# A change to a kernel

A Trainium2 kernel in Tile for eight cores. Each change is traced through the code before it is run; then its result is given, and at the end why.

## The inputs

From the reference program:

~~~python
D_MODEL = 1024
BATCH = 1
SEQ = 1024
DEPTH = 1
EPS = 1e-6
SSD_HEAD_DIM = 64
D_SSD = D_MODEL
SSD_HEADS = D_SSD // SSD_HEAD_DIM
SSD_GROUPS = 2
SSD_STATE = 128
CONV_K = 4
SSD_CHUNK = 128
CONV_CH = D_SSD + 2 * SSD_GROUPS * SSD_STATE
ATTN_HEAD_DIM = 64
D_ATTN = D_MODEL
ATTN_Q_HEADS = D_ATTN // ATTN_HEAD_DIM
ATTN_KV_HEADS = 2
Q_PER_KV = ATTN_Q_HEADS // ATTN_KV_HEADS
D_KV = ATTN_KV_HEADS * ATTN_HEAD_DIM
WINDOW = 128
ATTN_SCALE = ATTN_HEAD_DIM ** -0.5
D_MIX = D_SSD + D_ATTN
SPLITS = (D_SSD,
          D_SSD + CONV_CH,
          D_SSD + CONV_CH + SSD_HEADS,
          D_SSD + CONV_CH + SSD_HEADS + D_ATTN,
          D_SSD + CONV_CH + SSD_HEADS + D_ATTN + D_KV)
IN_DIM = D_SSD + CONV_CH + SSD_HEADS + D_ATTN + 2 * D_KV
MOE_GROUPS = 8
EXPERTS_PER_GROUP = 8
N_EXPERTS = MOE_GROUPS * EXPERTS_PER_GROUP
TOP_K = 2
D_FF_EXPERT = D_MODEL // 2
MOE_BLOCK = 128
kernel_name = "hymba_ssd_swa_sink_hmoe_block"
_drawn_inputs = setup_float32
def setup_float32(seed: int = 0) -> dict:
    key = jax.random.key(0)
    ks = jax.random.split(key, 20)
    f32 = jnp.float32
    nrm = lambda k, shp, sc: jax.random.normal(k, shp, f32) * sc
    dt0 = jnp.exp(jax.random.uniform(ks[5], (DEPTH, SSD_HEADS), f32)
                  * (math.log(0.1) - math.log(1e-3)) + math.log(1e-3))
    return {
        "x": nrm(ks[0], (BATCH, SEQ, D_MODEL), 1.0),
        "norm_mix": 1.0 + nrm(ks[1], (DEPTH, D_MODEL), 0.02),
        "w_in": nrm(ks[2], (DEPTH, D_MODEL, IN_DIM), D_MODEL ** -0.5),
        "conv_w": nrm(ks[3], (DEPTH, CONV_K, CONV_CH), CONV_K ** -0.5),
        "conv_b": nrm(ks[4], (DEPTH, CONV_CH), 0.02),
        "dt_bias": dt0 + jnp.log(-jnp.expm1(-dt0)),
        "a_log": jnp.log(jax.random.uniform(ks[6], (DEPTH, SSD_HEADS), f32, 1.0, 16.0)),
        "d_skip": 1.0 + nrm(ks[7], (DEPTH, SSD_HEADS), 0.02),
        "ssd_norm": 1.0 + nrm(ks[8], (DEPTH, D_SSD), 0.02),
        "attn_sinks": nrm(ks[9], (DEPTH, ATTN_Q_HEADS), 0.5),
        "attn_norm": 1.0 + nrm(ks[10], (DEPTH, D_ATTN), 0.02),
        "w_out": nrm(ks[11], (DEPTH, D_MIX, D_MODEL), D_MIX ** -0.5),
        "norm_ffn": 1.0 + nrm(ks[12], (DEPTH, D_MODEL), 0.02),
        "w_router_group": nrm(ks[13], (DEPTH, D_MODEL, MOE_GROUPS), D_MODEL ** -0.5),
        "w_router_expert": nrm(ks[14], (DEPTH, D_MODEL, N_EXPERTS), D_MODEL ** -0.5),
        "w_gate": nrm(ks[15], (DEPTH, N_EXPERTS, D_MODEL, D_FF_EXPERT), D_MODEL ** -0.5),
        "w_up": nrm(ks[16], (DEPTH, N_EXPERTS, D_MODEL, D_FF_EXPERT), D_MODEL ** -0.5),
        "w_down": nrm(ks[17], (DEPTH, N_EXPERTS, D_FF_EXPERT, D_MODEL), D_FF_EXPERT ** -0.5),
        "norm_final": 1.0 + nrm(ks[18], (D_MODEL,), 0.02),
    }
def setup_float32(seed=0):
    import zlib
    import numpy as np
    out = dict(_drawn_inputs(seed))
    spreads = {}
    factors = {'conv_b': 2.998,
     'd_skip': 5.121,
     'ssd_norm': 3.961,
     'attn_sinks': 6.396,
     'attn_norm': 3.609,
     'norm_ffn': 3.287,
     'norm_final': 2.905}
    for name, (base, spread) in spreads.items():
        noise = np.random.default_rng([zlib.crc32(name.encode()), seed]).standard_normal(out[name].shape)
        drawn = base * np.exp(spread * noise) if base else spread * noise
        out[name] = __import__('jax').numpy.asarray(drawn.astype(out[name].dtype))
    for name, factor in factors.items():
        out[name] = (out[name] * factor).astype(out[name].dtype)
    return out
def setup_inputs():
    return {k: jnp.asarray(v).astype(jnp.bfloat16) for k, v in setup_float32(0).items()}
~~~

## The kernel

This version passes the check below. Parts that the changes do not touch are left out, as marked.

~~~python
import numpy as np
import concourse.bass as bass
import concourse.tile as tile
from concourse import mybir
from concourse.kernels.custom_comms.mesh import tile_mesh_allgather_device, tile_mesh_alltoall_device
F32 = mybir.dt.float32
BF = mybir.dt.bfloat16
U32 = mybir.dt.uint32
I32 = mybir.dt.int32
AF = mybir.ActivationFunctionType
ALU = mybir.AluOpType
AX = mybir.AxisListType
GROUPS = [list(range(8))]
EPS = 1e-6
NEG = -1.0e30
NT = 3
def input_shard_spec():
    return {}
def _consts():
    i = np.arange(128)
    ident = np.eye(128)
    utri = (i[:, None] <= i[None, :]).astype(np.float64)
    ustrict = (i[:, None] < i[None, :]).astype(np.float64)
    mprev = np.where(i[None, :] > i[:, None], 0.0, NEG)
    mcur = np.where(i[None, :] <= i[:, None], 0.0, NEG)
    iota = np.broadcast_to(np.arange(64, dtype=np.float64)[None, :], (128, 64))
    return np.concatenate(
        [ident, utri, ustrict, mprev, mcur, mprev.T, mcur.T, iota], axis=1
    ).astype(np.float32)
def _sel12():
    r = np.arange(12) % 4
    m = (r[:, None] == np.arange(4)[None, :]).astype(np.float32)
    return np.ascontiguousarray(np.broadcast_to(m[:, :, None], (12, 4, 128)))
def kernel(tc, ins, outs):
    nc = tc.nc
    V, S, T, G = nc.vector, nc.scalar, nc.tensor, nc.gpsimd
# ... lines 37 to 39 left out
    hsave = nc.dram_tensor("hsave", [128, 1024], BF)
    rsave = nc.dram_tensor("rsave", [128, 64], F32)
# ... lines 42 to 44 left out
    with ExitStack() as es:
# ... lines 46 to 48 left out
        def bank(shape, dtype=F32):
            return pp.tile(shape, dtype, name="bank", tag="bank")
        mp_cm = tc.sbuf_pool(name="mp", bufs=1)
        mp = mp_cm.__enter__()
        x2 = mp.tile([128, 2, 1024], BF, name="x2")
        nc.sync.dma_start(out=x2[:, 1, :], in_=ins["x"][0, bass.ds(pid * 128, 128), :])
        nc.sync.dma_start(out=x2[:, 0, :], in_=ins["x"][0, bass.ds(((pid + 7) % 8) * 128, 128), :])
        prm = cp.tile([96, 128], BF, name="prm")
        V.memset(prm[:], 0.0)
        S.dma_start(out=prm[0:8, :], in_=ins["norm_mix"][0, :].rearrange("(t p) -> t p", p=128))
        S.dma_start(out=prm[8:56, :], in_=ins["conv_w"][0, :, :].rearrange("k (t p) -> (k t) p", p=128))
        S.dma_start(out=prm[56:68, :], in_=ins["conv_b"][0, :].rearrange("(t p) -> t p", p=128))
        cst = cp.tile([128, 960], F32, name="cst")
# ... lines 62 to 64 left out
        iota = cst[:, 896:960]
        identb = cp.tile([128, 128], BF, name="identb")
        G.memset(identb[:], 1.0)
        G.affine_select(identb[:], identb[:], [[1, 128]], ALU.is_equal, 0.0, base=0, channel_multiplier=-1)
        mhalf = cp.tile([128, 2], F32, name="mhalf")
        G.memset(mhalf[:], -0.5)
        flg = cp.tile([128, 4], F32, name="flg")
        nc.sync.dma_start(out=flg[:], in_=flag_d[bass.ds(pid, 1), :, :].rearrange("o p c -> (o p) c"))
        sm = cp.tile([128, 4, 16], BF, name="sm")
        for i, k in enumerate(("dt_bias", "a_log", "d_skip", "attn_sinks")):
            G.dma_start(out=sm[:, i, :], in_=ins[k][0, :].partition_broadcast(128))
        sel12f = cp.tile([12, 4, 128], F32, name="sel12f")
        def wtile(name):
            return wp.tile([128, 4096], BF, name=name, tag="w")
        w_in = ins["w_in"]
        def load_win(c0, n=512):
            t = wtile("win")
            v = t[:].rearrange("p (k c) -> p k c", k=8)
            nc.sync.dma_start(out=v[:, :, 0:n], in_=w_in[0, :, c0:c0 + n].rearrange("(k p) c -> p k c", p=128))
            return v
        wdt = cp.tile([128, 8, 16], BF, name="wdt")
# ... lines 86 to 103 left out
        gB = cp.tile([128, 2, 1024], BF, name="gB")
        wr = cp.tile([128, 8, 72], BF, name="wr")
        gbt = cp.tile([1, 8, 4], BF, name="gbt")
        gates = [0]
        def gate(after, before):
            n = gates[0]
            gates[0] += 1
            G.tensor_copy(gbt[:, n, :], after)
            nc.sync.dma_start(out=before[0:1, 0:4], in_=gbt[:, n, :])
# ... lines 113 to 118 left out
        We = {}
        def load_expert(n, tile_):
            j, w = eorder[n]
            src = ins[("w_gate", "w_up", "w_down")[w]][0, bass.ds(pid * 8 + j, 1), :, :].rearrange("o (k p) c -> p (o k) c", p=128)
            v = tile_[:].rearrange("p (k c) -> p k c", k=(8, 8, 4)[w])
            nc.sync.dma_start(out=v, in_=src)
            We[j, w] = v
        Wo = []
        def load_wout(i, after=None):
            t = wtile("wout")
            if after is not None:
                gate(after, t)
            v = t[:].rearrange("p (k c) -> p k c", k=4)
            nc.sync.dma_start(out=v, in_=ins["w_out"][0, 512 * i:512 * i + 512, :].rearrange("(k p) c -> p k c", p=128))
            Wo.append(v)
        def rstd_of(out, ssum, n):
            V.tensor_scalar(out, ssum, 1.0 / n, EPS, ALU.mult, ALU.add)
            G.tensor_tensor(out, out, mhalf[:, 0:out.shape[1]], ALU.pow)
        junk = mp.tile([128, 2, 1024], BF, name="junk", tag="sq")
        ssq = cp.tile([128, 2], F32, name="ssq")
        rs = cp.tile([128, 2], F32, name="rs")
        V.tensor_tensor_reduce(junk[:, 1, :], x2[:, 1, :], x2[:, 1, :], 1.0, 0.0, ALU.mult, ALU.add, ssq[:, 1:2])
        S.activation(junk[:, 0, :], x2[:, 0, :], AF.Square, accum_out=ssq[:, 0:1])
        rstd_of(rs[:], ssq[:], 1024.0)
        V.tensor_scalar(rs[:, 0:1], rs[:, 0:1], flg[:, 0:1], None, ALU.mult)
        pT = cp.tile([128, 96], F32, name="pT")
        pb = bank([128, 1024], BF)
        T.transpose(pb[:, 0:68], prm[0:68, :], identb[0:68, 0:68])
        V.tensor_copy(pT[:, 0:68], pb[:, 0:68])
        gmixT = pT[:, 0:8]
# ... lines 149 to 153 left out
        dhi = mp.tile([128, 2, 128], BF, name="dhi")
        dlo = mp.tile([128, 2, 128], BF, name="dlo")
        xhi = mp.tile([128, 8, 256], BF, name="xhi", tag="xhi")
        xlo = mp.tile([128, 8, 256], BF, name="xlo", tag="xlo")
# ... lines 158 to 170 left out
        ustrb = cp.tile([128, 128], BF, name="ustrb")
        onesf = cp.tile([128, 128], F32, name="onesf")
        G.memset(onesf[:], 1.0)
        onesb = cp.tile([128, 128], BF, name="onesb")
        G.memset(onesb[:], 1.0)
        smf = cp.tile([128, 4, 16], F32, name="smf")
        negA = cp.tile([128, 16], F32, name="negA")
        Dt = cp.tile([128, 8], F32, name="Dt")
        mask = cp.tile([128, 256], F32, name="mask")
        maskT = cp.tile([128, 2, 128], BF, name="maskT")
        sel12 = cp.tile([12, 4, 128], BF, name="sel12")
        fm = cp.tile([128, 1], F32, name="fm")
        G.tensor_scalar(fm[:], flg[:, 0:1], 1.0, -NEG, ALU.subtract, ALU.mult)
        def proj_T(ps, W, c0, lo, hi_):
            for k in range(8):
                for q, xx in enumerate((xhi, xlo)):
                    T.matmul(ps, W[:, k, c0:c0 + 128], xx[:, k, lo:hi_], start=(k == 0 and q == 0), stop=(k == 7 and q == 1))
        pd = bank([128, 512])
        for k in range(8):
            for q, xx in enumerate((xhi, xlo)):
                T.matmul(pd[:, 0:16], xx[:, k, 128:256], wdt[:, k, :], start=(k == 0 and q == 0), stop=(k == 7 and q == 1))
        G.tensor_copy(smf[:], sm[:])
        S.activation(negA[:], smf[:, 1, :], AF.Exp)
        G.tensor_scalar(negA[:], negA[:], -1.0, None, ALU.mult)
        dv = smf[:, 2, :].rearrange("p (t e) -> p t e", e=2)
        G.tensor_copy(Dt[0:64, :], dv[0:64, :, 0])
        G.tensor_copy(Dt[64:128, :], dv[64:128, :, 1])
        dts = mp.tile([128, 16], F32, name="dts")
        V.tensor_tensor(dts[:], pd[:, 0:16], smf[:, 0, :], ALU.add)
        S.activation(dts[:], dts[:], AF.Softplus)
        av = mp.tile([128, 16], F32, name="av")
        V.tensor_tensor(av[:], dts[:], negA[:], ALU.mult)
        acs = mp.tile([128, 2, 16], F32, name="acs")
        dend = mp.tile([128, 16], F32, name="dend")
        cdec = mp.tile([128, 16], F32, name="cdec")
        ddt = mp.tile([128, 16], F32, name="ddt")
        stpk = mp.tile([128, 8, 130], F32, name="stpk", tag="stpk")
        acc = mp.tile([128, 12, 128], F32, name="acc", tag="acc")
        uT = mp.tile([128, 12, 128], F32, name="uT")
        xdt = mp.tile([128, 16, 64], F32, name="xdt")
        xdd = mp.tile([128, 16, 64], F32, name="xdd", tag="xdd")
        Br = mp.tile([128, 2, 128], F32, name="Br")
        def conv_group(g3):
            pc = bank([128, 3, 131])
            for i in range(3):
                ct = g3 * 3 + i
                W = (Wxs0, Wxs1, Wbc)[ct // 4]
                proj_T(pc[:, i, :], W, (ct % 4) * 128, 125, 256)
            for i in range(3):
                ct = g3 * 3 + i
                S.activation(acc[:, ct, :], pc[:, i, 0:128], AF.Identity, bias=convb[:, ct:ct + 1], scale=convw[:, 0, ct:ct + 1])
            for kk in range(1, 4):
                for i in range(3):
                    ct = g3 * 3 + i
                    V.scalar_tensor_tensor(acc[:, ct, :], pc[:, i, kk:kk + 128], convw[:, kk, ct:ct + 1], acc[:, ct, :], ALU.mult, ALU.add)
            S.activation(uT[:, g3 * 3:g3 * 3 + 3, :], acc[:, g3 * 3:g3 * 3 + 3, :], AF.Silu)
        def xs_rows(hf):
            pt = bank([128, 512])
            for i in range(4):
                T.transpose(pt[:, i * 128:i * 128 + 128], uT[:, hf * 4 + i, :], ident)
            hs = slice(hf * 8, hf * 8 + 8)
            ptv = pt[:].rearrange("p (h c) -> p h c", c=64)
            V.tensor_tensor(xdd[:, hs, :], ptv, ddt[:, hs].unsqueeze(2).broadcast_to([128, 8, 64]), ALU.mult)
            V.tensor_tensor(xdt[:, hs, :], ptv, dts[:, hs].unsqueeze(2).broadcast_to([128, 8, 64]), ALU.mult)
        strx = mp.tile([128, 8, 130], F32, name="strx", tag="sq")
        G.tensor_scalar(mask[:, 0:128], mask0[:, 0:128], fm[:, 0:1], None, ALU.add)
        G.tensor_copy(mask[:, 128:256], mask0[:, 128:256])
        G.tensor_scalar(maskT[:, 0, :], maskT0[:, 0:128], fm[:, 0:1], None, ALU.add)
        G.tensor_copy(maskT[:, 1, :], maskT0[:, 128:256])
        G.tensor_copy(sel12[:], sel12f[:])
        G.tensor_copy(ustrb[:], ustr)
        cc1_cm = tc.collective(replica_groups=GROUPS, shared_outs=[strx[:]], sems=1)
        cc1 = cc1_cm.__enter__()
        conv_group(0)
        pa = bank([128, 512])
        T.matmul(pa[:, 0:16], utri, av[:], start=True, stop=True)
        T.matmul(pa[:, 16:32], onesf[:], av[:], start=True, stop=True)
        V.tensor_copy(acs[:].rearrange("p a b -> p (a b)"), pa[:, 0:32])
        V.tensor_tensor(dend[:], acs[:, 1, :], acs[:, 0, :], ALU.subtract)
        S.activation(dend[:], dend[:], AF.Exp)
        S.activation(cdec[:], acs[:, 1, :], AF.Exp)
        V.tensor_tensor(ddt[:], dend[:], dts[:], ALU.mult)
        V.tensor_copy(stpk[:, :, 128:130], cdec[:].rearrange("p (t e) -> p t e", e=2))
        conv_group(1)
        conv_group(2)
        xs_rows(0)
        conv_group(3)
        zs = mp.tile([128, 8, 128], F32, name="zs")
        def z_half(hf):
            pz = bank([128, 4, 128])
            for i in range(4):
                proj_T(pz[:, i, :], Wz[hf], i * 128, 128, 256)
            S.activation(zs[:, hf * 4:hf * 4 + 4, :], pz[:], AF.Silu)
        z_half(0)
        xs_rows(1)
        pt = bank([128, 512])
        for g in range(2):
            T.transpose(pt[:, g * 128:g * 128 + 128], uT[:, 8 + g, :], ident)
        S.copy(Br[:].rearrange("p a b -> p (a b)"), pt[:, 0:256])
        for g in range(2):
            pst = bank([128, 512])
            T.matmul(pst[:], Br[:, g, :], xdd[:, g * 8:g * 8 + 8, :].rearrange("p h c -> p (h c)"), start=True, stop=True)
            S.copy(stpk[:, g * 4:g * 4 + 4, 0:128], pst[:].rearrange("p (t c) -> p t c", t=4))
        cc1.remote_dma_broadcast_einops(strx[:], stpk[:], remote_sem=cc1.sems[0], rearrange="R n S c -> S n R c")
        z_half(1)
        cc1.wait_inc(cc1.sems[0], 16, acquire=[strx[:]])
        cc1_cm.__exit__(None, None, None)
        load_wout(0, strx[0:1, 0, 0:4])
        pvx = mp.tile([128, 8, 128], F32, name="pvx", tag="xdd")
        cc2_cm = tc.collective(replica_groups=GROUPS, shared_outs=[pvx[:]], sems=1)
        cc2 = cc2_cm.__enter__()
        qT = mp.tile([128, 8, 128], F32, name="qT")
        kT = mp.tile([128, 2, 256], F32, name="kT")
        vv = mp.tile([128, 2, 128], F32, name="vv")
        pk = bank([128, 2, 256])
# ... lines 286 to 288 left out
        pv = mp.tile([128, 8, 128], F32, name="pv", tag="stpk")
        V.memset(pv[:, 0, :], 0.0)
        for c in range(1, 8):
            for hh in range(2):
                cs = slice(hh * 64, hh * 64 + 64)
                V.scalar_tensor_tensor(pv[:, c, cs], pv[:, c - 1, cs], strx[:, c - 1, 128 + hh:129 + hh], strx[:, c - 1, cs], ALU.mult, ALU.add)
        cc2.remote_dma_broadcast_einops(pvx[:], pv[:], remote_sem=cc2.sems[0], rearrange="R n S c -> S n R c")
        cc2.wait_inc(cc2.sems[0], 16, acquire=[pvx[:]])
        cc2_cm.__exit__(None, None, None)
        load_wout(1, pvx[0:1, 0, 0:4])
        load_wout(2)
        load_wout(3)
        nc.sync.dma_start(out=gB[:, 0, :], in_=ins["norm_ffn"][0, :].partition_broadcast(128))
        nc.sync.dma_start(out=gB[:, 1, :], in_=ins["norm_final"][:].partition_broadcast(128))
        nc.sync.dma_start(out=wr[:, :, 0:8], in_=ins["w_router_group"][0, :, :].rearrange("(k p) c -> p k c", p=128))
        nc.sync.dma_start(out=wr[:, :, 8:72], in_=ins["w_router_expert"][0, :, :].rearrange("(k p) c -> p k c", p=128))
        for n in range(11):
            load_expert(n, wtile("we"))
# ... lines 307 to 311 left out
        mx = mp.tile([128, 16], F32, name="mx")
        ng = mp.tile([128, 16], F32, name="ng")
        den = mp.tile([128, 4, 8], F32, name="den")
        G.memset(den[:], 0.0)
        es_ = mp.tile([128, 16], F32, name="es_")
        nm3 = mp.tile([128, 4, 3, 4], BF, name="nm3")
        nmT = mp.tile([12, 4, 128], BF, name="nmT")
        def scores(q):
# ... lines 320 to 322 left out
            Pm = mp.tile([128, 4, 256], F32, name="Pm", tag="P", bufs=3)
            pj = mp.tile([128, 256], BF, name="pj")
# ... lines 325 to 339 left out
        def lse_rows(qs, qn):
            S.activation(es_[:, qs], es_[:, qs], AF.Ln)
            V.tensor_tensor(ng[:, qs], ng[:, qs], es_[:, qs], ALU.subtract)
            n4 = ng[:, qs].rearrange("p (q i) -> p q i", i=4)
            V.tensor_copy(nm3[:, qn, 0, :], n4)
            V.tensor_tensor(n4, n4, nm3[:, qn, 0, :], ALU.subtract)
            V.tensor_copy(nm3[:, qn, 1, :], n4)
            V.tensor_tensor(nm3[:, qn, 2, :], n4, nm3[:, qn, 1, :], ALU.subtract)
        cbm = mp.tile([128, 2, 128], F32, name="cbm")
        Eb = mp.tile([128, 8, 128], F32, name="Eb", tag="acc")
        def decay(q):
# ... lines 351 to 355 left out
            M = mp.tile([128, 4, 128], F32, name="M", bufs=2)
# ... lines 357 to 362 left out
        def ydiag(q, M):
            py = bank([128, 2, 128])
            for i in range(2):
                for e in range(2):
                    h = q * 4 + i * 2 + e
                    T.matmul(py[64 * e:64 * e + 64, i, :], xdt[:, h, :], M[:, 2 * i + e, :], start=True, stop=True)
            for i in range(2):
                t = q * 2 + i
                V.scalar_tensor_tensor(uT[:, t, :], uT[:, t, :], Dt[:, t:t + 1], py[:, i, :], ALU.mult, ALU.add)
        def ebc(hf):
            pe = bank([128, 4, 128])
            for i in range(4):
                t = hf * 4 + i
                for e in range(2):
                    h = 2 * t + e
                    T.matmul(pe[64 * e:64 * e + 64, i, :], av[:, h:h + 1].broadcast_to([128, 64]), utri, start=True, stop=True)
            S.activation(Eb[:, hf * 4:hf * 4 + 4, :], pe[:], AF.Exp)
        h_ = cp.tile([128, 1024], F32, name="h_")
        mhi = mp.tile([128, 16, 128], BF, name="mhi", tag="xhi")
        mlo = mp.tile([128, 16, 128], BF, name="mlo", tag="xlo")
        rr = mp.tile([128, 3], F32, name="rr")
        onec = onesf[:, 0:1]
        def sumsq_rstd(sqs, gi, n):
            pn = bank([128, 512])
            for i, a in enumerate(sqs):
                T.matmul(pn[0:1, 0:128], onec, a, start=(i == 0), stop=(i == len(sqs) - 1))
            rstd_from(pn, gi, n)
        def rstd_from(pn, gi, n):
            row = mp.tile([1, 128], F32, name="row", bufs=2)
            S.copy(row[:], pn[0:1, 0:128])
            pr = bank([128, 512])
            T.matmul(pr[:, 0:1], row[:], onesf[0:1, 0:1], start=True, stop=True)
            V.tensor_scalar(rr[:, gi:gi + 1], pr[:, 0:1], 1.0 / n, EPS, ALU.mult, ALU.add)
            G.tensor_tensor(rr[:, gi:gi + 1], rr[:, gi:gi + 1], mhalf[:, 0:1], ALU.pow)
        def wout(ts, gi):
            for c in range(2):
                ph = bank([128, 512])
                for n, k in enumerate(ts):
                    for q, mm in enumerate((mhi, mlo)):
                        T.matmul(ph[:], mm[:, k, :], Wo[k // 4][:, k % 4, c * 512:c * 512 + 512], start=(n == 0 and q == 0), stop=(n == len(ts) - 1 and q == 1))
                yield c, ph
        def h_add(gi, c, ph):
            cs = slice(c * 512, c * 512 + 512)
            V.scalar_tensor_tensor(h_[:, cs], ph[:], rr[:, gi:gi + 1], x2[:, 1, cs] if gi == 0 else h_[:, cs], ALU.mult, ALU.add)
        def attend(q):
# ... lines 408 to 412 left out
            PT = mp.tile([128, 2, 2, 2, 128], F32, name="PT", tag="P", bufs=3)
# ... lines 414 to 421 left out
            for e in range(2):
                for i2 in range(2):
                    for kb in range(2):
                        T.matmul(pts[e][:, i2, kb, :], sel12[:, 2 * i2 + e, :], nmT[:, q, :], start=False, stop=(i2 == 1 and kb == 1))
                S.activation(PT[:, e, :, :, :], pts[e][:], AF.Exp)
            return PT
        sqa = mp.tile([128, 8, 128], F32, name="sqa", tag="sq")
        def pv_(q, PT):
            j = q // 2
            po = bank([128, 2, 128])
            for kb in range(2):
                for e in range(2):
                    T.matmul(po[64 * e:64 * e + 64, :, :], vv[:, kb, 64 * j:64 * j + 64], PT[:, e, :, kb, :],
                             start=(kb == 0), stop=(kb == 1))
            for i2 in range(2):
                t = q * 2 + i2
                S.activation(mhi[:, 8 + t, :], po[:, i2, :], AF.Copy, scale=attn_n[:, t:t + 1])
                V.scalar_tensor_tensor(mlo[:, 8 + t, :], po[:, i2, :], attn_n[:, t:t + 1], mhi[:, 8 + t, :], ALU.mult, ALU.subtract)
            S.activation(sqa[:, 2 * q:2 * q + 2, :], po[:], AF.Square)
        def ssd_out(hf, pvx):
# ... lines 442 to 452 left out
            sq = mp.tile([128, 4, 128], F32, name="sqs", tag="stpk2")
# ... lines 454 to 500 left out
        def wo_mm(k, c):
            for q, mm in enumerate((mhi, mlo)):
                T.matmul(pha[c][:], mm[:, k, :], Wo[k // 4][:, k % 4, c * 512:c * 512 + 512], start=(k == 8 and q == 0), stop=(k == 15 and q == 1))
# ... lines 504 to 513 left out
        for c in range(2):
            for k in range(14, 16):
                wo_mm(k, c)
            h_add(2, c, pha[c])
        mp_cm.__exit__(None, None, None)
        ep = es.enter_context(tc.sbuf_pool(name="ep", bufs=1, reuse_waits="tile"))
        wp2 = es.enter_context(tc.sbuf_pool(name="wp2", bufs=5, reuse_waits="tile"))
        for n in range(11, 14):
            t = wp2.tile([128, 4096], BF, name="we2", tag="w2")
            if n == 11:
                gate(h_[0:1, 0:4], t)
            load_expert(n, t)
        xrc = ep.tile([128, NT, 1040], BF, name="xrc", tag="xr")
        cc3_cm = tc.collective(replica_groups=GROUPS, shared_outs=[xrc[:]], sems=1)
        cc3 = cc3_cm.__enter__()
        wrf = ep.tile([128, 8, 72], F32, name="wrf", tag="sg", bufs=2)
        G.tensor_copy(wrf[:], wr[:])
        hss = ep.tile([128, 4], F32, name="hss")
        jk0 = ep.tile([128, 512], BF, name="jk0", tag="hb", bufs=2)
        hrow = ep.tile([128, 1040], BF, name="hrow", tag="hr")
        hT = ep.tile([128, 8, 128], F32, name="hT", tag="yb")
        for c in range(2):
            pht = bank([128, 4, 128])
            for k4 in range(4):
                k = c * 4 + k4
                T.transpose(pht[:, k4, :], h_[:, k * 128:k * 128 + 128], ident)
            S.activation(jk0[:], h_[:, c * 512:c * 512 + 512], AF.Square, accum_out=hss[:, c:c + 1])
            V.tensor_tensor(hT[:, c * 4:c * 4 + 4, :], pht[:], gffnT[:, c * 4:c * 4 + 4].unsqueeze(2).broadcast_to([128, 4, 128]), ALU.mult)
        V.tensor_tensor(hss[:, 2:3], hss[:, 0:1], hss[:, 1:2], ALU.add)
        rstd_of(hss[:, 3:4], hss[:, 2:3], 1024.0)
        plT = bank([128, 512])
        for k in range(8):
            T.matmul(plT[0:72, 0:128], wrf[:, k, :], hT[:, k, :], start=(k == 0), stop=(k == 7))
        lgT = ep.tile([72, 128], F32, name="lgT")
        S.copy(lgT[:], plT[0:72, 0:128])
        pl = bank([128, 512])
        T.transpose(pl[:, 0:72], lgT[:], ident[0:72, 0:72])
        lg = ep.tile([128, 72], F32, name="lg")
        V.tensor_scalar(lg[:], pl[:, 0:72], hss[:, 3:4], None, ALU.mult)
        r8 = ep.tile([128, 2, 8], F32, name="r8")
        ix = ep.tile([128, 2, 8], U32, name="ix")
        ixf = ep.tile([128, 4], F32, name="ixf")
        r1 = ep.tile([128, 8], F32, name="r1")
        oh = ep.tile([128, 3, 8], F32, name="oh")
        ohb = ep.tile([128, 8], BF, name="ohb")
        ejg = ep.tile([128, 8, 8], F32, name="ejg")
        ig = ep.tile([128, 8], F32, name="ig")
        ig2 = ep.tile([128, 8], F32, name="ig2")
        pos = ep.tile([128, 2], F32, name="pos")
        ps8 = ep.tile([128, 8], F32, name="ps8")
# ... lines 564 to 566 left out
        V.tensor_copy(ixf[:, 0:1], ix[:, 0, 0:1])
        V.tensor_scalar(ohb[:], i8, ixf[:, 0:1], None, ALU.is_equal)
        V.tensor_copy(oh[:, 0, :], ohb[:])
        pp_ = bank([128, 512])
        T.matmul(pp_[:, 0:8], ustrb[:], ohb[:], start=True, stop=True)
        V.tensor_tensor_reduce(ps8[:], pp_[:, 0:8], oh[:, 0, :], 1.0, 0.0, ALU.mult, ALU.add, pos[:, 0:1])
        Sm = ep.tile([128, NT, 8, 16], BF, name="Sm")
        for t in range(NT):
            V.scalar_tensor_tensor(Sm[:, t, :, :], iota[:, 16 * t:16 * t + 16].unsqueeze(1).broadcast_to([128, 8, 16]), pos[:, 0:1],
                                   oh[:, 0, :].unsqueeze(2).broadcast_to([128, 8, 16]), ALU.is_equal, ALU.mult)
        for c in range(2):
            cs = slice(c * 512, c * 512 + 512)
            V.scalar_tensor_tensor(hrow[:, cs], h_[:, cs], hss[:, 3:4], gB[:, 0, cs], ALU.mult, ALU.mult)
        V.tensor_tensor(ejg[:], lg[:, 8:72].rearrange("p (g j) -> p j g", g=8), oh[:, 0, :].unsqueeze(1).broadcast_to([128, 8, 8]), ALU.mult)
        V.tensor_reduce(ig2[:], ejg[:], AX.X, ALU.add)
        V.max(r8[:, 1, :], ig2[:])
        V.max_index(ix[:, 1, :], r8[:, 1, :], ig2[:])
        V.tensor_scalar(r1[:, 0:1], r8[:, 0, 0:1], -1.0, None, ALU.mult)
        S.activation(ig[:], lg[:, 0:8], AF.Exp, bias=r1[:, 0:1], accum_out=r1[:, 1:2])
        V.tensor_tensor(r1[:, 3:4], r8[:, 1, 1:2], r8[:, 1, 0:1], ALU.subtract)
        S.activation(r1[:, 3:4], r1[:, 3:4], AF.Exp)
# ... lines 588 to 593 left out
        gt8 = ep.tile([128, 8], F32, name="gt8")
# ... lines 595 to 597 left out
        xsnd = ep.tile([128, NT, 1040], BF, name="xsnd", tag="xe")
        for t in range(NT):
            lT = Sm[:, t, :, :].rearrange("p g a -> p (g a)")
            p0, p1 = bank([128, 512]), bank([128, 512])
            T.matmul(p0[:], lT, hrow[:, 0:512], start=True, stop=True)
            T.matmul(p1[:], lT, hrow[:, 512:1024], start=True, stop=True)
            S.copy(xsnd[:, t, 0:512], p0[:])
            V.tensor_copy(xsnd[:, t, 512:1024], p1[:])
        p2 = bank([128, NT, 16])
        for t in range(NT):
            T.matmul(p2[:, t, :], Sm[:, t, :, :].rearrange("p g a -> p (g a)"), hrow[:, 1024:1040], start=True, stop=True)
        V.tensor_copy(xsnd[:, :, 1024:1040], p2[:])
        nc.sync.dma_start(out=hsave[:, :], in_=hrow[:, 0:1024])
        ST = ep.tile([128, NT, 128], BF, name="ST")
        pst2 = bank([128, 8, 128], BF)
        for t in range(NT):
            T.transpose(pst2[:, t, :], Sm[:, t, :, :].rearrange("p g a -> p (g a)"), identb[:])
        S.copy(ST[:], pst2[:, 0:NT, :])
        cc3.remote_dma_broadcast_einops(xrc[:], xsnd[:], remote_sem=cc3.sems[0], rearrange="R (S a) t c -> S (R a) t c")
        cc3.wait_inc(cc3.sems[0], 16, acquire=[xrc[:]])
        cc3_cm.__exit__(None, None, None)
        for n in range(14, 24):
            t = wp2.tile([128, 4096], BF, name="we2", tag="w2") if n < 16 else wtile("we")
            if n == 14:
                gate(xrc[0:1, 0, 0:4], t)
            load_expert(n, t)
        gte = ep.tile([128, NT, 8], F32, name="gte")
        V.tensor_tensor(gte[:], xrc[:, :, 1024:1032], xrc[:, :, 1032:1040], ALU.add)
        mk = ep.tile([128, NT, 8], F32, name="mk")
        mkb = ep.tile([128, NT, 8], BF, name="mkb")
# ... lines 628 to 634 left out
        posE = ep.tile([128, NT, 8], F32, name="posE")
        V.tensor_scalar(posE[:], mk[:], -1000.0, 1000.0, ALU.mult, ALU.add)
        V.tensor_tensor(posE[:].rearrange("p a b -> p (a b)"), posE[:].rearrange("p a b -> p (a b)"), ppe[:, 0:8 * NT], ALU.add)
        Sel = ep.tile([128, NT, 8, 64], BF, name="Sel")
# ... lines 639 to 643 left out
        xeT = ep.tile([128, 8, 512], BF, name="xeT", tag="xe")
        for hf in range(2):
            for k2 in range(4):
                px = bank([128, 2, 256])
                for kk in range(2):
                    k = k2 * 2 + kk
                    for t in range(NT):
                        T.matmul(px[:, kk, :], xrc[:, t, k * 128:k * 128 + 128], Sel[:, t, 4 * hf:4 * hf + 4, :].rearrange("p e s -> p (e s)"), start=(t == 0), stop=(t == NT - 1))
                (S.copy if k2 % 2 else V.tensor_copy)(xeT[:, 2 * k2:2 * k2 + 2, 256 * hf:256 * hf + 256], px[:])
        yb = ep.tile([128, 4, 1024], BF, name="yb", tag="yb")
        def gate_up(i):
            pg, pu = bank([128, 512]), bank([128, 512])
            for pp2, wi in ((pg, 0), (pu, 1)):
                for k in range(8):
                    for e in range(2):
                        T.matmul(pp2[64 * e:64 * e + 64, :], xeT[:, k, (2 * i + e) * 64:(2 * i + e) * 64 + 64], We[2 * i + e, wi][:, k, :],
                                 start=(k == 0), stop=(k == 7))
            sg = ep.tile([128, 512], F32, name="sg", tag="sg", bufs=2)
            hb = ep.tile([128, 512], BF, name="hb", tag="hb", bufs=2)
            S.activation(sg[:], pg[:], AF.Silu)
            V.tensor_tensor(hb[:], pu[:], sg[:], ALU.mult)
            pht = bank([128, 8, 128], BF)
            hbT = ep.tile([128, 4, 128], BF, name="hbT", bufs=2)
            return hb, pht, hbT
        def down(i, hb, pht, hbT):
            for f in range(4):
                T.transpose(pht[:, f, :], hb[:, f * 128:f * 128 + 128], identb[:])
            V.tensor_copy(hbT[:], pht[:, 0:4, :])
            pd_ = [bank([128, 512]) for _ in range(2)]
            for c in range(2):
                for f in range(4):
                    for e in range(2):
                        T.matmul(pd_[c][64 * e:64 * e + 64, :], hbT[:, f, 64 * e:64 * e + 64], We[2 * i + e, 2][:, f, c * 512:c * 512 + 512],
                                 start=(f == 0), stop=(f == 3))
            S.copy(yb[:, i, 0:512], pd_[0][:])
            V.tensor_copy(yb[:, i, 512:1024], pd_[1][:])
        Cmb = ep.tile([128, 4, 128 * NT], BF, name="Cmb", tag="hr")
        def combine_matrix():
            for t in range(NT):
                V.tensor_tensor(Sel[:, t, :, :], Sel[:, t, :, :], gte[:, t, :].unsqueeze(2).broadcast_to([128, 8, 64]), ALU.mult)
            for t in range(NT):
                pcm = bank([128, 8, 128], BF)
                for i in range(4):
                    T.transpose(pcm[:, i, :], Sel[:, t, 2 * i:2 * i + 2, :].rearrange("p e s -> p (e s)"), identb[:])
                S.copy(Cmb[:, :, t * 128:t * 128 + 128], pcm[:, 0:4, :])
        def comb(po, t, c, i0, i1):
            for i in range(i0, i1):
                T.matmul(po[:], Cmb[:, i, t * 128:t * 128 + 128], yb[:, i, c * 512:c * 512 + 512], start=(i == 0), stop=(i == 3))
        st0 = gate_up(0)
        combine_matrix()
        st1 = gate_up(1)
        down(0, *st0)
        st2 = gate_up(2)
        down(1, *st1)
        st3 = gate_up(3)
        down(2, *st2)
        pre = [bank([128, 512]) for _ in range(NT)]
        for t in range(NT):
            comb(pre[t], t, 0, 0, 3)
        yo = ep.tile([128, NT * 1040], BF, name="yo", tag="xr")
        yr = ep.tile([128, NT * 1040], BF, name="yr", tag="xe")
        cut = NT * 512
        yoc = [yo[:, 0:cut].rearrange("p (t c) -> p t c", t=NT), yo[:, cut:cut + NT * 520].rearrange("p (t c) -> p t c", t=NT)]
        yrc = [yr[:, 0:cut].rearrange("p (t c) -> p t c", t=NT), yr[:, cut:cut + NT * 520].rearrange("p (t c) -> p t c", t=NT)]
        V.tensor_scalar(posE[:], posE[:], 64.0, None, ALU.is_ge)
        V.tensor_tensor(yoc[1][:, :, 512:520], posE[:], gte[:], ALU.mult)
        cc4_cm = tc.collective(replica_groups=GROUPS, shared_outs=[yr[:]], sems=2)
        cc4 = cc4_cm.__enter__()
        down(3, *st3)
        for c in range(2):
            for t in range(NT):
                if c == 0:
                    po = pre[t]
                    comb(po, t, 0, 3, 4)
                else:
                    po = bank([128, 512])
                    comb(po, t, 1, 0, 4)
                (S.copy if t % 2 else V.tensor_copy)(yoc[c][:, t, 0:512], po[:])
            cc4.remote_dma_broadcast_einops(yrc[c], yoc[c], remote_sem=cc4.sems[c], rearrange="R (S a) t c -> S (R a) t c")
        pf = [bank([128, 512]) for _ in range(2)]
        for c in range(2):
            cc4.wait_inc(cc4.sems[c], 16, acquire=[yrc[c]])
            for t in range(NT):
                T.matmul(pf[c][:], ST[:, t, :], yrc[c][:, t, 0:512], start=(t == 0), stop=(t == NT - 1))
# ... lines 728 to 732 left out
        rg = ep.tile([128, 10], F32, name="rg")
# ... lines 734 to 739 left out
        anyi = ep.tile([1, 1], I32, name="anyi")
        V.tensor_copy(anyi[:], pr1[0:1, 0:1])
        left = nc.values_load(anyi[0:1, 0:1], min_val=0, max_val=128)
        with tc.If(left > 0):
            resid = ep.tile([128, 8, 8], F32, name="resid")
# ... lines 745 to 747 left out
            fl = ep.tile([64, 4], F32, name="fl")
# ... lines 749 to 754 left out
            oneh = ep.tile([64, 64], F32, name="oneh")
# ... lines 756 to 759 left out
            li = ep.tile([1, 65], I32, name="li")
            V.tensor_copy(li[:], pl4[0:1, 0:65])
            nexp = nc.values_load(li[0:1, 64:65], min_val=0, max_val=64)
            hro = ep.tile([128, 1024], BF, name="hro", tag="hr")
            nc.sync.dma_start(out=hro[:], in_=hsave[:, :])
            hnT = ep.tile([128, 8, 128], BF, name="hnT", tag="xe")
# ... lines 766 to 770 left out
            with tc.For_i(0, nexp, 1) as it:
# ... lines 772 to 778 left out
                gc = ep.tile([128, 1], F32, name="gc")
# ... lines 780 to 784 left out
                sg = ep.tile([128, 512], F32, name="sg", tag="sg", bufs=2)
                hb = ep.tile([128, 512], BF, name="hb", tag="hb", bufs=2)
# ... lines 787 to 791 left out
                hbT = ep.tile([128, 4, 128], BF, name="hbT", bufs=2)
# ... lines 793 to 799 left out
        jk = ep.tile([128, 512], F32, name="jk", tag="yb")
# ... lines 801 to 804 left out
        fin = ep.tile([128, 1024], BF, name="fin", tag="sg", bufs=2)
# ... lines 806 to 812 left out
~~~

## The check

Each version is built for the chip and then run in the instruction-level simulator with its race detector on. The run must end, and the outputs must be finite and agree with the reference within bounds. A version can fail by a data race, a semaphore race, a deadlock, NaN or inf, wrong values, a read of memory that it has not written, or a refusal by the build. The simulator fills memory that was never written with NaN and refuses most reads of bytes that still belong to an earlier tile. Tile gives a tile its slot at its first write; tiles of one tag take their slots in the order in which the code first writes them, while other ready work may be reordered; a deadlock over slots is found when the kernel is built. The race detector takes semaphore waits and drains, with what follows from them, as order. Queue order serves between TensorE's matmuls and transposes, except in the row-tile case below; on another engine it does not order a compute instruction's write after an earlier compute instruction's read, whatever the distance. It also counts as data races, when nothing orders them, two engines on one PSUM bank and 32-partition quadrant, reads included; two matmuls from different row tiles of one tiling mode into one bank and quadrant; and two Pool instructions in which different Q7 cores both read or both write the same 16 partitions, the cores being counted from each operand's start partition. A wait on an engine's compute instruction covers its earlier compute instructions. Most reads of SBUF or PSUM bytes last written under another tensor's name are refused, padding included.

## Change 1, to the kernel above

~~~diff
--- before.py
+++ after.py
@@ -72,7 +72,7 @@
         nc.sync.dma_start(out=flg[:], in_=flag_d[bass.ds(pid, 1), :, :].rearrange("o p c -> (o p) c"))
         sm = cp.tile([128, 4, 16], BF, name="sm")
         for i, k in enumerate(("dt_bias", "a_log", "d_skip", "attn_sinks")):
-            G.dma_start(out=sm[:, i, :], in_=ins[k][0, :].partition_broadcast(128))
+            S.dma_start(out=sm[:, i, :], in_=ins[k][0, :].partition_broadcast(128))
         sel12f = cp.tile([12, 4, 128], F32, name="sel12f")
         def wtile(name):
             return wp.tile([128, 4096], BF, name=name, tag="w")
@@ -138,7 +138,7 @@
         ssq = cp.tile([128, 2], F32, name="ssq")
         rs = cp.tile([128, 2], F32, name="rs")
         V.tensor_tensor_reduce(junk[:, 1, :], x2[:, 1, :], x2[:, 1, :], 1.0, 0.0, ALU.mult, ALU.add, ssq[:, 1:2])
-        S.activation(junk[:, 0, :], x2[:, 0, :], AF.Square, accum_out=ssq[:, 0:1])
+        V.tensor_tensor_reduce(junk[:, 0, :], x2[:, 0, :], x2[:, 0, :], 1.0, 0.0, ALU.mult, ALU.add, ssq[:, 0:1])
         rstd_of(rs[:], ssq[:], 1024.0)
         V.tensor_scalar(rs[:, 0:1], rs[:, 0:1], flg[:, 0:1], None, ALU.mult)
         pT = cp.tile([128, 96], F32, name="pT")
@@ -189,17 +189,8 @@
         for k in range(8):
             for q, xx in enumerate((xhi, xlo)):
                 T.matmul(pd[:, 0:16], xx[:, k, 128:256], wdt[:, k, :], start=(k == 0 and q == 0), stop=(k == 7 and q == 1))
-        G.tensor_copy(smf[:], sm[:])
-        S.activation(negA[:], smf[:, 1, :], AF.Exp)
-        G.tensor_scalar(negA[:], negA[:], -1.0, None, ALU.mult)
-        dv = smf[:, 2, :].rearrange("p (t e) -> p t e", e=2)
-        G.tensor_copy(Dt[0:64, :], dv[0:64, :, 0])
-        G.tensor_copy(Dt[64:128, :], dv[64:128, :, 1])
         dts = mp.tile([128, 16], F32, name="dts")
-        V.tensor_tensor(dts[:], pd[:, 0:16], smf[:, 0, :], ALU.add)
-        S.activation(dts[:], dts[:], AF.Softplus)
         av = mp.tile([128, 16], F32, name="av")
-        V.tensor_tensor(av[:], dts[:], negA[:], ALU.mult)
         acs = mp.tile([128, 2, 16], F32, name="acs")
         dend = mp.tile([128, 16], F32, name="dend")
         cdec = mp.tile([128, 16], F32, name="cdec")
@@ -223,6 +214,7 @@
                 for i in range(3):
                     ct = g3 * 3 + i
                     V.scalar_tensor_tensor(acc[:, ct, :], pc[:, i, kk:kk + 128], convw[:, kk, ct:ct + 1], acc[:, ct, :], ALU.mult, ALU.add)
+        def conv_silu(g3):
             S.activation(uT[:, g3 * 3:g3 * 3 + 3, :], acc[:, g3 * 3:g3 * 3 + 3, :], AF.Silu)
         def xs_rows(hf):
             pt = bank([128, 512])
@@ -239,9 +231,20 @@
         G.tensor_copy(maskT[:, 1, :], maskT0[:, 128:256])
         G.tensor_copy(sel12[:], sel12f[:])
         G.tensor_copy(ustrb[:], ustr)
-        cc1_cm = tc.collective(replica_groups=GROUPS, shared_outs=[strx[:]], sems=1)
+        pvx = mp.tile([128, 8, 128], F32, name="pvx")
+        cc1_cm = tc.collective(replica_groups=GROUPS, shared_outs=[strx[:], pvx[:]], sems=2)
         cc1 = cc1_cm.__enter__()
         conv_group(0)
+        G.tensor_copy(smf[:], sm[:])
+        S.activation(negA[:], smf[:, 1, :], AF.Exp)
+        G.tensor_scalar(negA[:], negA[:], -1.0, None, ALU.mult)
+        dv = smf[:, 2, :].rearrange("p (t e) -> p t e", e=2)
+        G.tensor_copy(Dt[0:64, :], dv[0:64, :, 0])
+        G.tensor_copy(Dt[64:128, :], dv[64:128, :, 1])
+        V.tensor_tensor(dts[:], pd[:, 0:16], smf[:, 0, :], ALU.add)
+        S.activation(dts[:], dts[:], AF.Softplus)
+        V.tensor_tensor(av[:], dts[:], negA[:], ALU.mult)
+        conv_group(1)
         pa = bank([128, 512])
         T.matmul(pa[:, 0:16], utri, av[:], start=True, stop=True)
         T.matmul(pa[:, 16:32], onesf[:], av[:], start=True, stop=True)
@@ -251,11 +254,14 @@
         S.activation(cdec[:], acs[:, 1, :], AF.Exp)
         V.tensor_tensor(ddt[:], dend[:], dts[:], ALU.mult)
         V.tensor_copy(stpk[:, :, 128:130], cdec[:].rearrange("p (t e) -> p t e", e=2))
-        conv_group(1)
+        conv_silu(0)
+        conv_silu(1)
         conv_group(2)
+        conv_silu(2)
         xs_rows(0)
         conv_group(3)
-        zs = mp.tile([128, 8, 128], F32, name="zs")
+        conv_silu(3)
+        zs = mp.tile([128, 8, 128], F32, name="zs", tag="zs")
         def z_half(hf):
             pz = bank([128, 4, 128])
             for i in range(4):
@@ -272,14 +278,10 @@
             T.matmul(pst[:], Br[:, g, :], xdd[:, g * 8:g * 8 + 8, :].rearrange("p h c -> p (h c)"), start=True, stop=True)
             S.copy(stpk[:, g * 4:g * 4 + 4, 0:128], pst[:].rearrange("p (t c) -> p t c", t=4))
         cc1.remote_dma_broadcast_einops(strx[:], stpk[:], remote_sem=cc1.sems[0], rearrange="R n S c -> S n R c")
+        load_wout(0, stpk[0:1, 7, 0:4])
         z_half(1)
         cc1.wait_inc(cc1.sems[0], 16, acquire=[strx[:]])
-        cc1_cm.__exit__(None, None, None)
-        load_wout(0, strx[0:1, 0, 0:4])
-        pvx = mp.tile([128, 8, 128], F32, name="pvx", tag="xdd")
-        cc2_cm = tc.collective(replica_groups=GROUPS, shared_outs=[pvx[:]], sems=1)
-        cc2 = cc2_cm.__enter__()
-        qT = mp.tile([128, 8, 128], F32, name="qT")
+        qT = mp.tile([128, 8, 128], F32, name="qT", tag="sq")
         kT = mp.tile([128, 2, 256], F32, name="kT")
         vv = mp.tile([128, 2, 128], F32, name="vv")
         pk = bank([128, 2, 256])
@@ -292,10 +294,10 @@
             for hh in range(2):
                 cs = slice(hh * 64, hh * 64 + 64)
                 V.scalar_tensor_tensor(pv[:, c, cs], pv[:, c - 1, cs], strx[:, c - 1, 128 + hh:129 + hh], strx[:, c - 1, cs], ALU.mult, ALU.add)
-        cc2.remote_dma_broadcast_einops(pvx[:], pv[:], remote_sem=cc2.sems[0], rearrange="R n S c -> S n R c")
-        cc2.wait_inc(cc2.sems[0], 16, acquire=[pvx[:]])
-        cc2_cm.__exit__(None, None, None)
-        load_wout(1, pvx[0:1, 0, 0:4])
+        cc1.remote_dma_broadcast_einops(pvx[:], pv[:], remote_sem=cc1.sems[1], rearrange="R n S c -> S n R c")
+        load_wout(1, pv[0:1, 7, 64:68])
+        cc1.wait_inc(cc1.sems[1], 16, acquire=[pvx[:]])
+        cc1_cm.__exit__(None, None, None)
         load_wout(2)
         load_wout(3)
         nc.sync.dma_start(out=gB[:, 0, :], in_=ins["norm_ffn"][0, :].partition_broadcast(128))
@@ -425,7 +427,7 @@
                         T.matmul(pts[e][:, i2, kb, :], sel12[:, 2 * i2 + e, :], nmT[:, q, :], start=False, stop=(i2 == 1 and kb == 1))
                 S.activation(PT[:, e, :, :, :], pts[e][:], AF.Exp)
             return PT
-        sqa = mp.tile([128, 8, 128], F32, name="sqa", tag="sq")
+        sqa = mp.tile([128, 8, 128], F32, name="sqa", tag="zs")
         def pv_(q, PT):
             j = q // 2
             po = bank([128, 2, 128])
@@ -518,7 +520,7 @@
         mp_cm.__exit__(None, None, None)
         ep = es.enter_context(tc.sbuf_pool(name="ep", bufs=1, reuse_waits="tile"))
         wp2 = es.enter_context(tc.sbuf_pool(name="wp2", bufs=5, reuse_waits="tile"))
-        for n in range(11, 14):
+        for n in range(11, 13):
             t = wp2.tile([128, 4096], BF, name="we2", tag="w2")
             if n == 11:
                 gate(h_[0:1, 0:4], t)
@@ -541,6 +543,9 @@
             V.tensor_tensor(hT[:, c * 4:c * 4 + 4, :], pht[:], gffnT[:, c * 4:c * 4 + 4].unsqueeze(2).broadcast_to([128, 4, 128]), ALU.mult)
         V.tensor_tensor(hss[:, 2:3], hss[:, 0:1], hss[:, 1:2], ALU.add)
         rstd_of(hss[:, 3:4], hss[:, 2:3], 1024.0)
+        for c in range(2):
+            cs = slice(c * 512, c * 512 + 512)
+            V.scalar_tensor_tensor(hrow[:, cs], h_[:, cs], hss[:, 3:4], gB[:, 0, cs], ALU.mult, ALU.mult)
         plT = bank([128, 512])
         for k in range(8):
             T.matmul(plT[0:72, 0:128], wrf[:, k, :], hT[:, k, :], start=(k == 0), stop=(k == 7))
@@ -572,11 +577,8 @@
         V.tensor_tensor_reduce(ps8[:], pp_[:, 0:8], oh[:, 0, :], 1.0, 0.0, ALU.mult, ALU.add, pos[:, 0:1])
         Sm = ep.tile([128, NT, 8, 16], BF, name="Sm")
         for t in range(NT):
-            V.scalar_tensor_tensor(Sm[:, t, :, :], iota[:, 16 * t:16 * t + 16].unsqueeze(1).broadcast_to([128, 8, 16]), pos[:, 0:1],
+            G.scalar_tensor_tensor(Sm[:, t, :, :], iota[:, 16 * t:16 * t + 16].unsqueeze(1).broadcast_to([128, 8, 16]), pos[:, 0:1],
                                    oh[:, 0, :].unsqueeze(2).broadcast_to([128, 8, 16]), ALU.is_equal, ALU.mult)
-        for c in range(2):
-            cs = slice(c * 512, c * 512 + 512)
-            V.scalar_tensor_tensor(hrow[:, cs], h_[:, cs], hss[:, 3:4], gB[:, 0, cs], ALU.mult, ALU.mult)
         V.tensor_tensor(ejg[:], lg[:, 8:72].rearrange("p (g j) -> p j g", g=8), oh[:, 0, :].unsqueeze(1).broadcast_to([128, 8, 8]), ALU.mult)
         V.tensor_reduce(ig2[:], ejg[:], AX.X, ALU.add)
         V.max(r8[:, 1, :], ig2[:])
@@ -602,25 +604,25 @@
             T.matmul(p0[:], lT, hrow[:, 0:512], start=True, stop=True)
             T.matmul(p1[:], lT, hrow[:, 512:1024], start=True, stop=True)
             S.copy(xsnd[:, t, 0:512], p0[:])
-            V.tensor_copy(xsnd[:, t, 512:1024], p1[:])
+            (S.copy if t < 2 else V.tensor_copy)(xsnd[:, t, 512:1024], p1[:])
         p2 = bank([128, NT, 16])
         for t in range(NT):
             T.matmul(p2[:, t, :], Sm[:, t, :, :].rearrange("p g a -> p (g a)"), hrow[:, 1024:1040], start=True, stop=True)
         V.tensor_copy(xsnd[:, :, 1024:1040], p2[:])
-        nc.sync.dma_start(out=hsave[:, :], in_=hrow[:, 0:1024])
         ST = ep.tile([128, NT, 128], BF, name="ST")
         pst2 = bank([128, 8, 128], BF)
         for t in range(NT):
             T.transpose(pst2[:, t, :], Sm[:, t, :, :].rearrange("p g a -> p (g a)"), identb[:])
         S.copy(ST[:], pst2[:, 0:NT, :])
         cc3.remote_dma_broadcast_einops(xrc[:], xsnd[:], remote_sem=cc3.sems[0], rearrange="R (S a) t c -> S (R a) t c")
+        for n in range(13, 24):
+            t = wp2.tile([128, 4096], BF, name="we2", tag="w2") if n < 16 else wtile("we")
+            if n == 13:
+                gate(xsnd[0:1, NT - 1, 1036:1040], t)
+            nc.sync.dma_start(out=hsave[:, :], in_=hrow[:, 0:1024])
+            load_expert(n, t)
         cc3.wait_inc(cc3.sems[0], 16, acquire=[xrc[:]])
         cc3_cm.__exit__(None, None, None)
-        for n in range(14, 24):
-            t = wp2.tile([128, 4096], BF, name="we2", tag="w2") if n < 16 else wtile("we")
-            if n == 14:
-                gate(xrc[0:1, 0, 0:4], t)
-            load_expert(n, t)
         gte = ep.tile([128, NT, 8], F32, name="gte")
         V.tensor_tensor(gte[:], xrc[:, :, 1024:1032], xrc[:, :, 1032:1040], ALU.add)
         mk = ep.tile([128, NT, 8], F32, name="mk")
@@ -651,24 +653,31 @@
                         T.matmul(px[:, kk, :], xrc[:, t, k * 128:k * 128 + 128], Sel[:, t, 4 * hf:4 * hf + 4, :].rearrange("p e s -> p (e s)"), start=(t == 0), stop=(t == NT - 1))
                 (S.copy if k2 % 2 else V.tensor_copy)(xeT[:, 2 * k2:2 * k2 + 2, 256 * hf:256 * hf + 256], px[:])
         yb = ep.tile([128, 4, 1024], BF, name="yb", tag="yb")
-        def gate_up(i):
-            pg, pu = bank([128, 512]), bank([128, 512])
-            for pp2, wi in ((pg, 0), (pu, 1)):
-                for k in range(8):
-                    for e in range(2):
-                        T.matmul(pp2[64 * e:64 * e + 64, :], xeT[:, k, (2 * i + e) * 64:(2 * i + e) * 64 + 64], We[2 * i + e, wi][:, k, :],
-                                 start=(k == 0), stop=(k == 7))
+        stt = {}
+        def gu_mm(i, wi):
+            pp2 = bank([128, 512])
+            for k in range(8):
+                for e in range(2):
+                    T.matmul(pp2[64 * e:64 * e + 64, :], xeT[:, k, (2 * i + e) * 64:(2 * i + e) * 64 + 64], We[2 * i + e, wi][:, k, :],
+                             start=(k == 0), stop=(k == 7))
+            return pp2
+        def gate_mm(i):
             sg = ep.tile([128, 512], F32, name="sg", tag="sg", bufs=2)
+            S.activation(sg[:], gu_mm(i, 0)[:], AF.Silu)
+            stt[i] = sg
+        def up_mm(i):
             hb = ep.tile([128, 512], BF, name="hb", tag="hb", bufs=2)
-            S.activation(sg[:], pg[:], AF.Silu)
-            V.tensor_tensor(hb[:], pu[:], sg[:], ALU.mult)
+            V.tensor_tensor(hb[:], gu_mm(i, 1)[:], stt[i][:], ALU.mult)
+            stt[i] = hb
+        def hid_T(i):
             pht = bank([128, 8, 128], BF)
             hbT = ep.tile([128, 4, 128], BF, name="hbT", bufs=2)
-            return hb, pht, hbT
-        def down(i, hb, pht, hbT):
             for f in range(4):
-                T.transpose(pht[:, f, :], hb[:, f * 128:f * 128 + 128], identb[:])
+                T.transpose(pht[:, f, :], stt[i][:, f * 128:f * 128 + 128], identb[:])
             V.tensor_copy(hbT[:], pht[:, 0:4, :])
+            stt[i] = hbT
+        def down(i):
+            hbT = stt[i]
             pd_ = [bank([128, 512]) for _ in range(2)]
             for c in range(2):
                 for f in range(4):
@@ -689,17 +698,28 @@
         def comb(po, t, c, i0, i1):
             for i in range(i0, i1):
                 T.matmul(po[:], Cmb[:, i, t * 128:t * 128 + 128], yb[:, i, c * 512:c * 512 + 512], start=(i == 0), stop=(i == 3))
-        st0 = gate_up(0)
+        gate_mm(0)
+        up_mm(0)
+        gate_mm(1)
+        hid_T(0)
         combine_matrix()
-        st1 = gate_up(1)
-        down(0, *st0)
-        st2 = gate_up(2)
-        down(1, *st1)
-        st3 = gate_up(3)
-        down(2, *st2)
+        up_mm(1)
+        down(0)
+        gate_mm(2)
+        hid_T(1)
+        up_mm(2)
+        down(1)
+        gate_mm(3)
+        hid_T(2)
+        up_mm(3)
+        down(2)
         pre = [bank([128, 512]) for _ in range(NT)]
         for t in range(NT):
             comb(pre[t], t, 0, 0, 3)
+        hid_T(3)
+        pre1 = [bank([128, 512]) for _ in range(2)]
+        for t in range(2):
+            comb(pre1[t], t, 1, 0, 3)
         yo = ep.tile([128, NT * 1040], BF, name="yo", tag="xr")
         yr = ep.tile([128, NT * 1040], BF, name="yr", tag="xe")
         cut = NT * 512
@@ -709,12 +729,15 @@
         V.tensor_tensor(yoc[1][:, :, 512:520], posE[:], gte[:], ALU.mult)
         cc4_cm = tc.collective(replica_groups=GROUPS, shared_outs=[yr[:]], sems=2)
         cc4 = cc4_cm.__enter__()
-        down(3, *st3)
+        down(3)
         for c in range(2):
             for t in range(NT):
                 if c == 0:
                     po = pre[t]
                     comb(po, t, 0, 3, 4)
+                elif t < 2:
+                    po = pre1[t]
+                    comb(po, t, 1, 3, 4)
                 else:
                     po = bank([128, 512])
                     comb(po, t, 1, 0, 4)
~~~

### Trace

1. Hunks in order.
   - H1: the `sm` loads move from the Pool queue to `S.dma_start`.
   - H2: the second `ssq` sum moves to V.
   - H3, H6: the `smf`/`negA`/`Dt`/`dts`/`av` block moves after `conv_group(0)`.
   - H4, H6, H7: Silu is split out as `conv_silu`.
   - H5, H8, H9: `pvx` gets its own slot; `cc1` owns both `strx` and `pvx` with 2 semaphores; `cc2` goes; `qT` takes tag "sq"; the `load_wout` gates read `stpk` and `pv`.
   - H10: `sqa` moves to tag "zs".
   - H11, H15: expert 13 moves; loads 13 to 23 and `hsave` come before the cc3 wait.
   - H12, H13: the `hrow` scaling comes earlier; `Sm` goes to G.
   - H14: the `p1` copies for t<2 go to S.
   - H16, H17: the expert pipeline is split, using `stt`.
   - H18: `pre1` holds two extra partial banks.

2. H1 and H2. `sm` is BF and the inputs are bf16, so there is no cast. The Trainium skill (DMA page) ties casting and accumulation to the Pool queue and lets the scalar queue do plain copies. In H2 both operands are SBUF tiles starting at partition 0, the accumulator column is F32, and `ssq` columns 0 and 1 are both written before `rstd_of`. No fault.

3. H3. Does anything read `av`, `dts` or `negA` before it is written? The first reader of `av` is the `pa` matmul, now after `conv_group(1)`, and `V.tensor_tensor(av[:]...` stands before that. `ddt` reads `dts` later still. `pd` stays open across one `pc` bank, so two banks are live. `Dt[64:128]` is a Pool copy counted from core 0, reading partitions 64..127 that cores 4-7 wrote in `smf`. That is a tracked RAW on `smf`, which Tile turns into a wait. No other printed Pool instruction reads those `smf` bytes or writes that half of `Dt`.

4. H4 Silu split. `conv_group(0)` writes `acc` 0..2, `conv_group(1)` 3..5, then Silu 0 and 1 fill `uT` 0..5. `conv_silu(2)` fills 6..8. `xs_rows(0)` transposes `uT` 0..3, present. `conv_silu(3)` fills 9..11; `xs_rows(1)` takes 4..7, and the `Br` transposes take 8 and 9. All written.

5. Space in mp. `pvx` adds 8*128*4 = 4096 bytes. `qT` joins "sq", whose largest tile is `strx` at 8*130*4 = 4160, so 4096 bytes go away. `sqa` joins `zs`, both 4096. The net is zero; "xdd" keeps its size for `xdd` alone.

6. Collective merge. Could a peer write `pvx` before this core is ready? `pvx` has a private slot with no earlier owner in this pool, and it is named in `shared_outs=[strx[:], pvx[:]]`, entered before either broadcast. Semaphore 0 receives the `strx` broadcast and is waited at 16; semaphore 1 receives the `pvx` broadcast and is waited at 16. They are separate counters, so one round cannot fill the other's count. The second broadcast reads `pv`, which depends on `strx` after the first wait. `acquire=[pvx[:]]` comes before the exit, and `ssd_out` reads come later.

7. Reuse of `strx` by `qT`. All peers' writes to `strx` are counted by the first wait. Local readers are the `pv` loop, c=1 (`strx` index 0) to c=7 (index 6). `qT`'s first write must wait for these. Its write is in a left-out region; if that precedes the `pv` loop in code, is there a cycle? The loop needs `strx`, and `pv` needs the "stpk" slot, which is freed by the cc1 send and the new gate copy. Neither needs `qT`, and V's loop uses no PSUM. Ready work may be moved ahead, so no cycle shows.

8. Gates. `stpk[0:1, 7, 0:4]` is written by the `S.copy` for g=1; `pv[0:1, 7, 64:68]` by c=7, hh=1. Both are [1,4] and match `gbt[:, n, :]`. The number of gate calls is unchanged. `load_wout(0)` may wait for a W slot still used by later projections; those projections do not depend on it.

9. H10. `sqa` waits for every read of `zs`. Those reads are in `ssd_out`, partly left out, and the call order of `pv_` against `ssd_out` is left out too. If `pv_` came first, each `po` bank would stay held until `ssd_out` had run. The visible tail has `wo_mm` for k=14..15 and `h_add(2, ...)` last, which suits attention finishing last. Nothing printed gives a cycle; the point stays open.

10. H12, H13. `hrow[:, 0:1024]` needs `h_`, `hss[:, 3:4]` and `gB`, all earlier. `G.scalar_tensor_tensor` has operands `iota` (in `cst`), `pos`, `oh` and output `Sm`, all SBUF, so the Pool's ban on PSUM is respected. Every operand starts at partition 0, so each core stays on its own 16 partitions. `pos` and `oh` come from V, a tracked dependency. t=0,1,2 write disjoint `Sm` slices, `iota` 0:16 to 32:48.

11. H14. `p0` and `p1` are separate banks. At t=0,1 S reads both in turn; at t=2 V reads `p1` while S reads `p0`, a different bank. No collision.

12. H15. The `hsave` copy stands at loop level, so it runs for n=13, 14, ... 23: eleven stores of the same 128x1024 block. Does this race? Each writes the same DRAM bytes, and the DMA page gives no order between DMAs on one queue without a semaphore. Tile tracks WAW on accesses and emits the waits, and the later read `in_=hsave[:, :]` already relies on tracking of this tensor. The data are identical each time, since `hrow[:, 0:1024]` is not rewritten. Wasteful, with the same final content.

13. Slots with H15. w2 gets n=11..15, five tiles in five slots. n=16..23 use tag "w"; late ones may wait for first experts to be consumed after the cc3 wait. Could that block the wait? The broadcast is traced before them and needs none of them. The `Cmb` tile in "hr" needs all eleven `hrow` reads, and `combine_matrix` follows `up_mm(0)`. Even if the last `hsave` sat behind a load that waits on the first gate or up weights, `gate_mm(0)` and `up_mm(0)` do not need `Cmb`. No cycle is visible; the "w" buffer count is left out.

14. H16 tags. "sg": `wrf`, sg0, sg1, sg2, sg3 over 2 slots; sg2 needs sg0 read by `up_mm(0)`, sg3 needs `up_mm(1)`, both earlier in code. "hb": `jk0`, hb0, hb1, hb2, hb3; hb2 needs `hid_T(0)`, hb3 needs `hid_T(1)`, both earlier. `hbT`: the third needs `down(0)`, the fourth `down(1)`, both earlier. `stt[0]` goes sg, hb, hbT, and `down(0)` reads hbT; the same holds for 1 to 3.

15. H18 banks. `pre` 3, `pht` 1, `pre1` 2, `pd_` 2: eight at most, with `pht` released once `hbT` is copied. Each partial starts with i=0 in its own bank, so no `first_mm` clears another group. For c=1, t<2, `comb(po, t, 1, 3, 4)` adds i=3 with stop; t=2 runs 0..3. `yb` 0..2 are complete after `down(2)`, and index 3 after `down(3)`. `yo` takes "xr" after the `px` reads; `yr` takes "xe" after `up_mm(3)`.

16. Weighing. No certain fault appears. The riskiest new access is the peers' write into `pvx` under the merged collective, closed by its private slot and `shared_outs=[strx[:], pvx[:]]` with its own semaphore. Remaining doubts are a slot deadlock from `sqa` in "zs" or from the loads before the cc3 wait, and the eleven `hsave` stores. The forecast is a pass.

Verdict before the run: it passes the check (chance of passing: 69 in 100).

### Result

The version was refused by the build.

~~~text
ValueError: I-1546: Engine Pool is invalid for TensorScalarPtr instruction. Must be DVE. A scalar_tensor_tensor runs only on the Vector engine (DVE), and the compiler refuses the program. Use nc.vector.scalar_tensor_tensor
~~~

## Trying a fix

The message says that a scalar_tensor_tensor was placed on Engine Pool, where its instruction TensorScalarPtr is invalid, and that it must be on DVE. The line is H12's `G.scalar_tensor_tensor(Sm[:, t, :, :], ...`, which the change set in place of `V.scalar_tensor_tensor`; the loop builds it three times, for t = 0, 1, 2. Step 10 cleared operand memories, partitions and dependencies, but not whether Pool has the instruction. The repair has to supply an engine that does, or instructions that Pool has. Putting this one line back on V keeps the fused compare and multiply and the rest of the change, the earlier `hrow` scaling included. Splitting it into two Pool instructions would add an intermediate result. Every other printed scalar_tensor_tensor is on V, so no second place needs mending.

~~~diff
--- before.py
+++ after.py
@@ -578,5 +578,5 @@
         Sm = ep.tile([128, NT, 8, 16], BF, name="Sm")
         for t in range(NT):
-            G.scalar_tensor_tensor(Sm[:, t, :, :], iota[:, 16 * t:16 * t + 16].unsqueeze(1).broadcast_to([128, 8, 16]), pos[:, 0:1],
+            V.scalar_tensor_tensor(Sm[:, t, :, :], iota[:, 16 * t:16 * t + 16].unsqueeze(1).broadcast_to([128, 8, 16]), pos[:, 0:1],
                                    oh[:, 0, :].unsqueeze(2).broadcast_to([128, 8, 16]), ALU.is_equal, ALU.mult)
         V.tensor_tensor(ejg[:], lg[:, 8:72].rearrange("p (g j) -> p j g", g=8), oh[:, 0, :].unsqueeze(1).broadcast_to([128, 8, 8]), ALU.mult)
~~~

The three `Sm` writes return to the instruction and engine of the passing kernel, with the same operands, so this refusal goes and no space is added. The build stopped before the rest was judged. A slot deadlock through `sqa` in tag "zs", through loads 13 to 23, or through the eleven `hsave` stores that `Cmb` must await may still be hidden. No printed order closes such a cycle, so a pass is more likely. Chance of passing: 77 in 100.

The patched version passed the check.

The run confirms that moving the three `Sm` writes to V removes the refusal, and that none of the doubts about slots or the `hsave` stores fails the check. It proves no other hunk separately, and the patched version was not run on a chip. The patch cures the fault. It gives up one part of the change, the `Sm` work on Pool.

## Why change 1 failed

The rule that decides the case is the build's own: the fused operation exists on the Vector engine alone, whatever its operands are. No dependency, slot or semaphore is involved. Before the change these lines were protected by standing on `V`, where the same operands were accepted.

On a chip. The build refuses this version, so no program exists and nothing reaches a chip.

The trace in hindsight. Step 10 went wrong. It visited the deciding line and listed "all SBUF, so the Pool's ban on PSUM is respected" and "each core stays on its own 16 partitions". It took for granted that Pool has the instruction.

The printed code held a warning. The fused calls in `conv_group`, the `pv` loop, `ydiag`, `h_add`, `pv_` and `hrow` are all on `V`, while the printed Pool calls are `tensor_copy`, `tensor_scalar`, `tensor_tensor`, `memset`, `affine_select` and, before the change, DMA starts. That is a warning and not proof.

Step 16's "No certain fault appears" is therefore false: it left the engine change out of its doubts and named slots and the `hsave` stores instead. The eleven stores counted in step 12 are right, for n=13 to 23. The patched version leaves them alone and passes with them. Step 1 labels its hunks up to H18, while the printed diff has 16; nothing in the result turns on that.

To carry over. When a change moves an instruction to another engine, check first that the engine has that instruction, apart from operand memory and partitions. A fused scalar_tensor_tensor is refused on Pool, while `tensor_scalar` and `tensor_tensor` there are accepted with the ops that this kernel's calls use.
